# Expert-output staging and stores split into two column halves, with related changes to the routing-list and weight-ring waits

A Trainium2 kernel in raw Bass, reviewed for correctness before it was run.

## The reference

~~~python
import functools
import jax, jax.numpy as jnp
from jax import lax
import numpy as np
D_MODEL = 1024
BATCH = 1
SEQ = 512
DEPTH = 2
DEC_BATCH = 1
DEC_SEQ = 64
PAST_LEN = 256
CHUNK = 64
Q_BLOCK = 128
N_HEADS = 8
Q_LORA = 256
KV_LORA = 128
NOPE_DIM = 64
ROPE_DIM = 32
V_DIM = 64
QK_DIM = NOPE_DIM + ROPE_DIM
ATTN_W = N_HEADS * V_DIM
POOL_W = D_MODEL - ATTN_W
POOL_WINDOWS = (2, 4, 8, 16)
POOL_GROUPS = len(POOL_WINDOWS)
POOL_GC = POOL_W // POOL_GROUPS
POOL_HIST = max(POOL_WINDOWS) - 1
IN_W = Q_LORA + KV_LORA + ROPE_DIM + POOL_W
MIX_W = ATTN_W + POOL_W
D_FF = 128 * ((8 * D_MODEL // 3 + 127) // 128)
N_EXPERTS = 8
TOP_K = 2
D_EXPERT = D_FF // 2
N_DENSE = (DEPTH + 1) // 2
N_MOE = DEPTH // 2
ROPE_THETA = 10000.0
EPS = 1e-6
ATTN_SCALE = QK_DIM ** -0.5
NEG_INF = -1e30
kernel_name = 'hymba_mla_pool_stream_step'
def rms_norm(x, g):
    xf = x.astype(jnp.float32)
    y = xf * lax.rsqrt(jnp.mean(xf * xf, axis=-1, keepdims=True) + EPS)
    return (y * g.astype(jnp.float32)).astype(x.dtype)
def rope_tables(pos0, T):
    pos = jnp.arange(T, dtype=jnp.float32) + pos0
    inv = 1.0 / (ROPE_THETA ** (jnp.arange(0, ROPE_DIM, 2, dtype=jnp.float32) / ROPE_DIM))
    ang = pos[:, None] * inv[None, :]
    return jnp.cos(ang), jnp.sin(ang)
def apply_rope(x, cos, sin):
    extra = x.ndim - 3
    shp = (1, cos.shape[0]) + (1,) * extra + (cos.shape[1],)
    c = cos.reshape(shp)
    s = sin.reshape(shp)
    xf = x.astype(jnp.float32)
    half = ROPE_DIM // 2
    x1, x2 = xf[..., :half], xf[..., half:]
    return jnp.concatenate([x1 * c - x2 * s, x1 * s + x2 * c], axis=-1).astype(x.dtype)
def mla_queries(q_lat, p, cos, sin):
    B, T = q_lat.shape[:2]
    q = (rms_norm(q_lat, p['g_q_lat']) @ p['w_uq']).reshape(B, T, N_HEADS, QK_DIM)
    qn = rms_norm(q[..., :NOPE_DIM], p['g_qn_nope'])
    qr = apply_rope(rms_norm(q[..., NOPE_DIM:], p['g_qn_rope']), cos, sin)
    return qn, qr
def mla_cache_rows(kv_lat, kr_raw, p, cos, sin):
    ckv = rms_norm(kv_lat, p['g_kv_lat'])
    kr = apply_rope(rms_norm(kr_raw, p['g_kn_rope']), cos, sin)
    return ckv, kr
def mla_expand(ckv, p):
    B, S = ckv.shape[:2]
    kv = (ckv @ p['w_ukv']).reshape(B, S, N_HEADS, NOPE_DIM + V_DIM)
    kn = rms_norm(kv[..., :NOPE_DIM], p['g_kn_nope'])
    v = kv[..., NOPE_DIM:]
    return kn, v
def attend(qn, qr, kn, kr, v, mask):
    s = (jnp.einsum('bqhd,bkhd->bhqk', qn, kn).astype(jnp.float32)
         + jnp.einsum('bqhr,bkr->bhqk', qr, kr).astype(jnp.float32)) * ATTN_SCALE
    if mask is not None:
        s = jnp.where(mask[None, None], s, NEG_INF)
    prob = jax.nn.softmax(s, axis=-1).astype(v.dtype)
    return jnp.einsum('bhqk,bkhd->bqhd', prob, v)
def prompt_attention(qn, qr, kn, kr, v):
    B, T = qn.shape[:2]
    nb = T // Q_BLOCK
    qn_b = qn.reshape(B, nb, Q_BLOCK, N_HEADS, NOPE_DIM).transpose(1, 0, 2, 3, 4)
    qr_b = qr.reshape(B, nb, Q_BLOCK, N_HEADS, ROPE_DIM).transpose(1, 0, 2, 3, 4)
    key_chunk = jnp.arange(T) // CHUNK
    def block(args):
        qn_i, qr_i, i = args
        q_chunk = (i * Q_BLOCK + jnp.arange(Q_BLOCK)) // CHUNK
        mask = key_chunk[None, :] <= q_chunk[:, None]
        return attend(qn_i, qr_i, kn, kr, v, mask)
    out = lax.map(block, (qn_b, qr_b, jnp.arange(nb)))
    return out.transpose(1, 0, 2, 3, 4).reshape(B, T, ATTN_W)
def pool_mix(u, hist, pos0, w_pool, pool_scale):
    B, T = u.shape[:2]
    ext = jnp.concatenate([hist, u], axis=1)
    ef = ext.astype(jnp.float32)
    cs = jnp.concatenate([jnp.zeros((B, 1, POOL_W), jnp.float32), jnp.cumsum(ef, axis=1)], axis=1)
    pos = jnp.arange(T, dtype=jnp.float32) + pos0
    end = cs[:, POOL_HIST + 1:]
    parts = []
    for g, w in enumerate(POOL_WINDOWS):
        sl = slice(g * POOL_GC, (g + 1) * POOL_GC)
        start = POOL_HIST + 1 - w
        wsum = end[..., sl] - cs[:, start:start + T, sl]
        cnt = jnp.minimum(pos + 1.0, float(w))[None, :, None]
        parts.append(wsum / cnt - ef[:, POOL_HIST:, sl])
    d = jnp.concatenate(parts, axis=-1).astype(u.dtype).reshape(B, T, POOL_GROUPS, POOL_GC)
    y = jnp.einsum('btgc,gcd->btgd', d, w_pool).reshape(B, T, POOL_W) * pool_scale
    return y, ext[:, -POOL_HIST:]
def token_mixer(h, pos0, ckv_past, kr_past, pool_hist, p):
    B, T = h.shape[:2]
    z = h @ p['w_in']
    o1 = Q_LORA
    o2 = o1 + KV_LORA
    o3 = o2 + ROPE_DIM
    q_lat, kv_lat, kr_raw, u = z[..., :o1], z[..., o1:o2], z[..., o2:o3], z[..., o3:]
    cos, sin = rope_tables(pos0, T)
    qn, qr = mla_queries(q_lat, p, cos, sin)
    ckv_new, kr_new = mla_cache_rows(kv_lat, kr_raw, p, cos, sin)
    if ckv_past is None:
        kn, v = mla_expand(ckv_new, p)
        attn = prompt_attention(qn, qr, kn, kr_new, v)
        pool_hist = jnp.zeros((B, POOL_HIST, POOL_W), u.dtype)
    else:
        ckv_all = jnp.concatenate([ckv_past, ckv_new], axis=1)
        kr_all = jnp.concatenate([kr_past, kr_new], axis=1)
        kn, v = mla_expand(ckv_all, p)
        attn = attend(qn, qr, kn, kr_all, v, None).reshape(B, T, ATTN_W)
    pool_out, pool_new = pool_mix(u, pool_hist, pos0, p['w_pool'], p['pool_scale'])
    y = jnp.concatenate([attn, pool_out], axis=-1) @ p['w_out']
    return y, ckv_new, kr_new, pool_new
def swiglu(h, wg, wu, wd):
    return (jax.nn.silu(h @ wg) * (h @ wu)) @ wd
def moe_swiglu(h, w_router, b_router, wg, wu, wd):
    logits = (h @ w_router).astype(jnp.float32) + b_router.astype(jnp.float32)
    top_v, top_i = lax.top_k(logits, TOP_K)
    top_w = jax.nn.softmax(top_v, axis=-1)
    comb = jnp.sum(jax.nn.one_hot(top_i, N_EXPERTS, dtype=jnp.float32) * top_w[..., None],
                   axis=-2).astype(h.dtype)
    out = jnp.zeros_like(h)
    for e in range(N_EXPERTS):
        out = out + comb[..., e:e + 1] * swiglu(h, wg[e], wu[e], wd[e])
    return out
def trunk_layer(x, c, pos0, ckv_past, kr_past, pool_hist, p, ffn):
    mod = jax.nn.silu(c) @ p['w_ada'] + p['b_ada']
    sh1, sc1, g1, sh2, sc2, g2 = [m[:, None, :] for m in jnp.split(mod, 6, axis=-1)]
    h = rms_norm(x, p['g_mix']) * (1.0 + sc1) + sh1
    y, ckv_new, kr_new, pool_new = token_mixer(h, pos0, ckv_past, kr_past, pool_hist, p)
    x = x + g1 * y
    h = rms_norm(x, p['g_ffn']) * (1.0 + sc2) + sh2
    x = x + g2 * ffn(h)
    return x, ckv_new, kr_new, pool_new
def setup_inputs(seed: int = 0) -> dict:
    key = jax.random.key(seed)
    ks = jax.random.split(key, 31)
    f32 = jnp.float32
    D = D_MODEL
    def nrm(k, shape, scale=1.0):
        return jax.random.normal(k, shape, f32) * scale
    def gain(k, shape):
        return 1.0 + 0.05 * jax.random.normal(k, shape, f32)
    return {
        'x_prompt': nrm(ks[0], (BATCH, SEQ, D)),
        'x_sample': nrm(ks[1], (DEC_BATCH, DEC_SEQ, D)),
        'c_prompt': nrm(ks[2], (BATCH, D)),
        'c_sample': nrm(ks[3], (DEC_BATCH, D)),
        'cache_ckv': nrm(ks[4], (DEPTH, DEC_BATCH, PAST_LEN, KV_LORA)),
        'cache_krope': nrm(ks[5], (DEPTH, DEC_BATCH, PAST_LEN, ROPE_DIM)),
        'state_pool': nrm(ks[6], (DEPTH, DEC_BATCH, POOL_HIST, POOL_W)),
        'g_mix': gain(ks[7], (DEPTH, D)),
        'g_ffn': gain(ks[8], (DEPTH, D)),
        'w_ada': nrm(ks[9], (DEPTH, D, 6 * D), D ** -0.5),
        'b_ada': nrm(ks[10], (DEPTH, 6 * D), 0.02),
        'w_in': nrm(ks[11], (DEPTH, D, IN_W), D ** -0.5),
        'g_q_lat': gain(ks[12], (DEPTH, Q_LORA)),
        'g_kv_lat': gain(ks[13], (DEPTH, KV_LORA)),
        'w_uq': nrm(ks[14], (DEPTH, Q_LORA, N_HEADS * QK_DIM), Q_LORA ** -0.5),
        'w_ukv': nrm(ks[15], (DEPTH, KV_LORA, N_HEADS * (NOPE_DIM + V_DIM)), KV_LORA ** -0.5),
        'g_qn_nope': gain(ks[16], (DEPTH, NOPE_DIM)),
        'g_qn_rope': gain(ks[17], (DEPTH, ROPE_DIM)),
        'g_kn_nope': gain(ks[18], (DEPTH, NOPE_DIM)),
        'g_kn_rope': gain(ks[19], (DEPTH, ROPE_DIM)),
        'w_pool': nrm(ks[20], (DEPTH, POOL_GROUPS, POOL_GC, POOL_GC), POOL_GC ** -0.5),
        'pool_scale': gain(ks[21], (DEPTH, POOL_W)),
        'w_out': nrm(ks[22], (DEPTH, MIX_W, D), MIX_W ** -0.5),
        'w_ffn_gate': nrm(ks[23], (N_DENSE, D, D_FF), D ** -0.5),
        'w_ffn_up': nrm(ks[24], (N_DENSE, D, D_FF), D ** -0.5),
        'w_ffn_down': nrm(ks[25], (N_DENSE, D_FF, D), D_FF ** -0.5),
        'w_router': nrm(ks[26], (N_MOE, D, N_EXPERTS), D ** -0.5),
        'b_router': nrm(ks[27], (N_MOE, N_EXPERTS), 0.01),
        'w_exp_gate': nrm(ks[28], (N_MOE, N_EXPERTS, D, D_EXPERT), D ** -0.5),
        'w_exp_up': nrm(ks[29], (N_MOE, N_EXPERTS, D, D_EXPERT), D ** -0.5),
        'w_exp_down': nrm(ks[30], (N_MOE, N_EXPERTS, D_EXPERT, D), D_EXPERT ** -0.5),
    }
def reference(x_prompt, x_sample, c_prompt, c_sample, cache_ckv, cache_krope, state_pool,
              g_mix, g_ffn, w_ada, b_ada, w_in, g_q_lat, g_kv_lat, w_uq, w_ukv,
              g_qn_nope, g_qn_rope, g_kn_nope, g_kn_rope, w_pool, pool_scale, w_out,
              w_ffn_gate, w_ffn_up, w_ffn_down, w_router, b_router,
              w_exp_gate, w_exp_up, w_exp_down):
    xp, xs = x_prompt, x_sample
    ckv_p, kr_p, pool_p = [], [], []
    ckv_s, kr_s, pool_s = [], [], []
    for l in range(DEPTH):
        p = {
            'g_mix': g_mix[l], 'g_ffn': g_ffn[l], 'w_ada': w_ada[l], 'b_ada': b_ada[l],
            'w_in': w_in[l], 'g_q_lat': g_q_lat[l], 'g_kv_lat': g_kv_lat[l],
            'w_uq': w_uq[l], 'w_ukv': w_ukv[l],
            'g_qn_nope': g_qn_nope[l], 'g_qn_rope': g_qn_rope[l],
            'g_kn_nope': g_kn_nope[l], 'g_kn_rope': g_kn_rope[l],
            'w_pool': w_pool[l], 'pool_scale': pool_scale[l], 'w_out': w_out[l],
        }
        j = l // 2
        if l % 2 == 0:
            ffn = functools.partial(swiglu, wg=w_ffn_gate[j], wu=w_ffn_up[j], wd=w_ffn_down[j])
        else:
            ffn = functools.partial(moe_swiglu, w_router=w_router[j], b_router=b_router[j],
                                    wg=w_exp_gate[j], wu=w_exp_up[j], wd=w_exp_down[j])
        xp, a, b, cc = trunk_layer(xp, c_prompt, 0, None, None, None, p, ffn)
        xs, d, e, f = trunk_layer(xs, c_sample, PAST_LEN, cache_ckv[l], cache_krope[l],
                                  state_pool[l], p, ffn)
        ckv_p.append(a)
        kr_p.append(b)
        pool_p.append(cc)
        ckv_s.append(d)
        kr_s.append(e)
        pool_s.append(f)
    return (xp, xs,
            jnp.stack(ckv_p), jnp.stack(kr_p), jnp.stack(pool_p),
            jnp.stack(ckv_s), jnp.stack(kr_s), jnp.stack(pool_s))
_drawn_inputs = setup_inputs
def setup_inputs(seed=0):
    import zlib
    import numpy as np
    out = dict(_drawn_inputs(seed))
    spreads = {}
    factors = {'g_qn_rope': 8.0, 'b_router': 6.15, 'g_qn_nope': 2.926, 'g_kn_nope': 5.362}
    for name, (base, spread) in spreads.items():
        noise = np.random.default_rng([zlib.crc32(name.encode()), seed]).standard_normal(out[name].shape)
        drawn = base * np.exp(spread * noise) if base else spread * noise
        out[name] = __import__('jax').numpy.asarray(drawn.astype(out[name].dtype))
    for name, factor in factors.items():
        out[name] = (out[name] * factor).astype(out[name].dtype)
    return out
~~~

## The kernel before

This version passed the check below.

Parts that the change does not touch are left out, as marked.

~~~python
import math
from contextlib import ExitStack
import concourse.bass as bass
from concourse import mybir
ALU = mybir.AluOpType
ACT = mybir.ActivationFunctionType
F32 = mybir.dt.float32
U32 = mybir.dt.uint32
F32R = mybir.dt.float32r
AX = mybir.AxisListType
P = 128
D = 1024
KD = D // P
T_P, T_S = 512, 64
T = T_P + T_S
HALF = T // 2
DEPTH = 2
PAST = 256
CHUNK = 64
NH = 8
Q_LORA, KV_LORA = 256, 128
NOPE, ROPE, VD = 64, 32, 64
QK = NOPE + ROPE
LAT = Q_LORA + KV_LORA + ROPE
POOL_G = 4
HIST = 15
N_EXP = 8
F_EXP = 1408
KF = F_EXP // P
W_GU = (512, 512, 384)
W_DN = 512
GRP_T = 3
GRP = GRP_T * P
MAX_OVER = 2
REST = 32
LIST_T = GRP_T + 1
LIST = LIST_T * P
N_LIST = N_EXP + MAX_OVER + 1
MOE_SLOTS = 6
MOE_SLOT = 2048
V_END = 2 * 3 * MOE_SLOT
N_TURNS = (KF + 1) // 2
DENSE_UNITS = 2 * KF + 2 * KD
NORM_T = 96
NORM_N = T // NORM_T
N_DENSE_PARTS = 2
EPS = 1e-6
SCALE = QK ** -0.5
NEG = -1e30
TILES = [(t * P, min(P, T - t * P)) for t in range((T + P - 1) // P)]
KEYS = T_P + PAST + T_S
KTILES = [(t * P, min(P, KEYS - t * P)) for t in range((KEYS + P - 1) // P)]
NT, NKT = len(TILES), len(KTILES)
EXT = HIST + T_P + HIST + T_S
S_AT = HIST + T_P
SLOTS = 5
SLOT = 2 * KF * P
ADA_W = 256
ADA_PARTS = KD // 2
ADA_JOBS = 6 * DEPTH
EXP_N = KF + KD // 2
UNITS = [(i, h) for i in range(NT) for h in range(NH)]
MASKS = T_P // P
QKM = QK + MASKS
S_BUF, P_BUF, T_BUF = 3, 3, 2
OW_BUF = 3
O_PARTS = ((0, HALF), (HALF, T_P), (T_P, T))
O_TILES = (3, 4, 5)
POOL_LO_AT = [i + 1 if i < 4 else i + 2 for i in range(2 * POOL_G)]
O_LO_AT = (5, 10, 11)
O_LO = 11
TURN_AT = [u + sum(NH * i + NH < u for i in range(NT)) for u in range(len(UNITS))]
SPREAD_AT = [NH * i + NH + 1 + i if i < NT - 1 else len(UNITS) + NT - 1 for i in range(NT)]
TURNS = len(UNITS) + NT
EXPERT_UNITS = [(w, c, j) for c in range(3) for w in "gu" for j in range(2)]
EXPERT_UNITS += [("d", 0, 0), ("d", 0, 1), ("d", 1, 0), ("d", 1, 1), ("d", 0, 2), ("d", 1, 2)]
UNITS_G = len(EXPERT_UNITS)
# ... lines 78 to 80 left out
UNIT_COLS = [unit_rows(u)[0] * unit_rows(u)[1] for u in range(UNITS_G)]
UNIT_AT = [sum(UNIT_COLS[:u]) for u in range(UNITS_G)]
PAIR_AT = {5: 0, 7: 1, 9: 2, 11: 3, 13: 4, 14: 5}
ROWS_AT = {15: 0, 16: 1, 17: 2}
def ada_slot(n):
    return n % SLOTS if n < 2 * ADA_PARTS else 1 + n % 2 if n < 20 else 1 + n % 3 if n < 30 else 1 + (n + 1) % 4
CHUNKS = [("ada", n, ada_slot(n)) for n in range(2 * ADA_PARTS)]
# ... lines 88 to 92 left out
SLOT_OF = {(kind, n): s for kind, n, s in CHUNKS}
FILL_OF = {(kind, n): [x[2] for x in CHUNKS[:i + 1]].count(s) for i, (kind, n, s) in enumerate(CHUNKS)}
PREVIOUS = {(kind, n): next(((k, m) for k, m, r in reversed(CHUNKS[:i]) if r == s), None) for i, (kind, n, s) in enumerate(CHUNKS)}
EVENTS = [e for n in range(2 * ADA_PARTS, ADA_JOBS * ADA_PARTS)
          for e in ([("chunk", n), ("turn", n // ADA_PARTS)] if n % ADA_PARTS == ADA_PARTS - 1 else [("chunk", n)])]
PLACES = [("t", t) for t in range(NT)]
PLACES += [p for j in range(NT + NKT) for p in ([("q", j), ("r", j)] if j % 4 < 3 else [("q", j)])]
A_COST = [(2, 3, 4, 5, 4)[i] for i, _ in UNITS]
A_STEP = 0.95 * sum(A_COST) / sum(1 for _ in EVENTS[len(PLACES) - 3:])
# ... lines 102 to 106 left out
U_PARTS = [(0, KD)] + [(i, n) for i, halves in enumerate((2, 2, 1, 2, 1, 2, 1), 1) for n in [KD // halves] * halves]
U_AT = {j: (i, [p for p, _ in U_PARTS[:j]].count(i) * n, n) for j, (i, n) in enumerate(U_PARTS)}
U_COPIES = (1, 2, 1, 2, 1, 2, 1, 2)
DIFF_AT = {u: b for b, u in enumerate((8, 14, 20, 26))}
FIRST_A = next(n for (kind, n), at in zip(EVENTS, STEPS) if kind == "chunk" and at[0] == "a")
ADA_AT = {step: [e for e, at in zip(EVENTS, STEPS) if at == step] for step in STEPS}
PACK = (("cs", (2, NT, ROPE)), ("ptab", (POOL_G, 16)), ("glat", (DEPTH, 3)), ("pscale", (DEPTH, POOL_G)), ("iota8", (1, N_EXP)), ("before", (1, P)),
        ("econst", (4, N_EXP)), ("tok_id", (1, NT)), ("iota", (1, P)), ("grow", (DEPTH, 2, ROPE)), ("br", (1, N_EXP)),
        ("g96", (DEPTH, 2)))
PACK_AT = {name: sum(math.prod(q) for _, q in PACK[:i]) for i, (name, _) in enumerate(PACK)}
PACK_W = sum(math.prod(q) for _, q in PACK)
def build(nc, d, o):
    with ExitStack() as ctx:
        def sb(name, shape, dt=F32):
            return ctx.enter_context(nc.sbuf_tensor(name, shape, dt))
        def sem(name):
            return ctx.enter_context(nc.semaphore(name))
        PS = ctx.enter_context(nc.psum_tensor("PS", [P, 8, 512], F32))
# ... lines 125 to 172 left out
        def msb(name, shape, dt=F32):
            return mixer_only.enter_context(nc.sbuf_tensor(name, shape, dt))
# ... lines 175 to 177 left out
        V = work[:, NH * (T + KEYS):].rearrange("p (t n) -> p t n", t=NKT)
# ... lines 179 to 207 left out
        def osb(name, shape):
            return out_only.enter_context(nc.sbuf_tensor(name, shape, F32R))
# ... lines 210 to 214 left out
        def dsb(name, shape):
            return dense_only.enter_context(nc.sbuf_tensor(name, shape, F32R))
# ... lines 217 to 223 left out
        w_hi = sb("w_hi", [P, 3, MOE_SLOT], F32R)
        w_lo = sb("w_lo", [P, 3, MOE_SLOT], F32R)
        hg_hi = sb("hg_hi", [P, KD, GRP], F32R)
        hg_lo = sb("hg_lo", [P, KD, GRP], F32R)
        mt_hi = sb("mt_hi", [P, KF, GRP], F32R)
        mt_lo = sb("mt_lo", [P, KF, GRP], F32R)
        expert_ring = big[:, 0:MOE_SLOTS * MOE_SLOT].rearrange("p (s n) -> p s n", s=MOE_SLOTS)
        rest = big[:, MOE_SLOTS * MOE_SLOT:]
        mg = rest[:, 0:GRP_T * D].rearrange("p (b t n) -> p b t n", b=2, t=GRP_T)
        yg = rest[:, 0:GRP_T * D].rearrange("p (t n) -> p t n", t=GRP_T)
        hg = rest[:, GRP_T * D:2 * GRP_T * D].rearrange("p (t n) -> p t n", t=GRP_T)
        h_rows = big[:, SLOTS * SLOT - NT * D:SLOTS * SLOT].rearrange("p (t n) -> p t n", t=NT)
        back = big[:, 2 * MOE_SLOT:2 * MOE_SLOT + 2 * NT * P + 8 * D]
        weigh = back[:, 0:2 * NT * P].rearrange("p (t k n) -> p t k n", t=NT, k=2)
        found = back[:, 2 * NT * P:].rearrange("p (t k n) -> p t k n", t=4, k=2)
        ow_hi_done, ow_lo_done, oh_done, o_hi_done, o_lo_done = (
            sem("ow_hi_done"), sem("ow_lo_done"), sem("oh_done"), sem("o_hi_done"), sem("o_lo_done"))
        const_in, x_in = sem("const_in"), sem("x_in")
        past_in = sem("past_in")
# ... lines 243 to 272 left out
            sem("lg_done"), sem("top_done"), sem("tw_done"), sem("picked_done"), sem("rank_done"), sem("pos_done"), sem("tab_ready"))
        rows_T, rows_copied, rows_stored, scattered, list_in = (
            sem("rows_T"), sem("rows_copied"), sem("rows_stored"), sem("scattered"), sem("list_in"))
        wr_in, lg_copied, found0_done, list0_done, tok0_done = (
            sem("wr_in"), sem("lg_copied"), sem("found0_done"), sem("list0_done"), sem("tok0_done"))
        zero_set, y_cleared, first_in = sem("zero_set"), sem("y_cleared"), [sem(f"first_in{t}") for t in range(GRP_T)]
        gathered, gtok_done, g_T, g_hi, g_lo = sem("gathered"), sem("gtok_done"), sem("g_T"), sem("g_hi"), sem("g_lo")
        hi_done, lo_done, unit_done = sem("hi_done"), sem("lo_done"), sem("unit_done")
        rest_done = sem("rest_done")
        gsilu, gmid, m_T, m_hi, m_lo, y_copied, y_stored = (
            sem("gsilu"), sem("gmid"), sem("m_T"), sem("m_hi"), sem("m_lo"), sem("y_copied"), sem("y_stored"))
        back_in, weighed, back_T, added = [sem(f"back_in{t}") for t in range(NT)], sem("weighed"), sem("back_T"), sem("added")
        act_chain, dve_chain, pool_chain = sem("act_chain"), sem("dve_chain"), sem("pool_chain")
        PARTS = N_DENSE_PARTS
        row_dst = nc.dram_tensor("h_rows", (T, D), F32, kind="Internal").ap()
        y_dst = nc.dram_tensor("y_slots", ((N_LIST - 1) * LIST, D), F32, kind="Internal").ap()
        list_dst = nc.dram_tensor("slot_list", (N_LIST * LIST, 1), U32, kind="Internal").ap()
        def dense_buffers(g):
            return (dw3_hi, dw3_lo) if g == 2 else (dw_hi[:, g % 2, :], dw_lo[:, g % 2, :])
        def dense_half(u):
# ... lines 293 to 296 left out
        ROUNDS = [0, 1, 2, 2 + N_DENSE_PARTS, 3 + N_DENSE_PARTS]
        RMS_BANK = (4, 6, 6, 6)
        ROW_BANK, FIRST_BANK = (4, 2, 6, 4, 2), (6, 4, 6)
        U_BANK, Q_BANK, O_BANK, POOL_BANK = 6, (2, 0), (5, 6), (1, 2, 0, 7)
        QKT = NT + NKT
        CONSTS = 3
# ... lines 303 to 312 left out
        def _(sp):
# ... lines 314 to 356 left out
            for dst, src in ((bada, "b_ada"), (gmix, "g_norm")):
                sp.dma_start(dst[:], d[src]).then_inc(mod_in, 16)
            for n in range(3, 2 * ADA_PARTS):
                fill_ada(n)
# ... lines 361 to 403 left out
            def expert_unit(e, u, split):
                if split is not None:
                    sp.wait_ge(lo_done, split)
                    sp.wait_ge(rest_done, split - 1 if u != MOE_SLOTS and isinstance(split, int) else split)
                a, w = UNIT_AT[u], UNIT_COLS[u]
                if isinstance(e, int):
# ... lines 410 to 418 left out
                    sp.wait_ge(rows_stored, 16 * NT)
                    sp.wait_ge(first_in[GRP_T - 1], 16)
                for s_ in range(u * MOE_SLOT // SLOT, ((u + 1) * MOE_SLOT - 1) // SLOT + 1):
                    sp.wait_ge(*released(*[(k, n) for k, n, r in CHUNKS if r == s_][-1]))
                expert_unit(0, u, None)
            for e in range(N_EXP):
                for u in range(UNITS_G):
                    if e or u >= MOE_SLOTS:
                        expert_unit(e, u, e * UNITS_G + u - MOE_SLOTS + 1)
                    if e == 0 and u == 13:
                        sp.wait_ge(scattered, 16 * 2 * NT)
                        sp.dma_start(slot_tok[:], list_dst.rearrange("(g p) o -> p (g o)", p=P),
                                     allow_slow_non_contiguous=True).then_inc(list_in, 16)
            sp.wait_ge(tab_ready, 1)
            n_over = sp.value_load(tab[0:1, 12:13], min_val=0, max_val=MAX_OVER)
            for j in range(MAX_OVER):
                with sp.If(n_over > j):
                    e = sp.value_load(tab[0:1, 10 + j:11 + j], min_val=0, max_val=N_EXP - 1)
                    for u in range(UNITS_G):
                        expert_unit(e, u, (N_EXP + j) * UNITS_G + u - MOE_SLOTS + 1)
            for u in range(2):
                expert_unit(0, u, n_over * UNITS_G + N_EXP * UNITS_G + u - MOE_SLOTS + 1)
            for t, (at, n) in enumerate(TILES):
                sp.wait_ge(added, t + 1)
# ... lines 443 to 445 left out
        def _(pe):
# ... lines 447 to 501 left out
            def mixer(l):
# ... lines 503 to 604 left out
                U = len(UNITS)
# ... lines 606 to 795 left out
            def group(i):
# ... lines 797 to 816 left out
                with block(f"after_three{i}"):
                    pe.br(f"group{i + 1}" if i + 1 < N_EXP else "groups_done")
            def large_group(i, kind, tiles, rest):
                with block(f"{kind}{i}"):
                    at = group_tiles(i, kind, tiles, rest)
                    pe.br(f"after_{kind}{i}").branch_hint(at)
            def group_tiles(i, kind, tiles, rest):
# ... lines 824 to 828 left out
                def rest_unit(u):
# ... lines 830 to 833 left out
                    if w == "g" and j == 0:
                        pe.wait_ge(*((gsilu, i * 3 + c) if c else (y_copied, i * 2 + 1)))
                    if w == "u" and j == 0:
                        pe.wait_ge(*((gmid, i * 3 + c) if c else (y_copied, i * 2 + 2)))
                    if w == "d":
                        if j == 0:
                            pe.wait_ge(gmid if c else gsilu, i * 3 + 3)
                        if c == 0:
                            pe.wait_ge(m_lo, i * N_TURNS + 2 * j + 2)
                    pe.wait_ge(expert_full[u % MOE_SLOTS], (i * (UNITS_G // MOE_SLOTS) + u // MOE_SLOTS + 1) * 16)
                    src = mt_rest if w == "d" else hg_rest
                    last = KF - 1 if w == "d" else KD - 1
# ... lines 846 to 853 left out
                for u, (w, c, j) in enumerate(EXPERT_UNITS):
                    if u in PAIR_AT:
                        q = PAIR_AT[u]
                        pe.wait_ge(gmid, i * 3 + q // 2 + 1)
                        pe.wait_ge(*((m_lo, i * N_TURNS + q) if q else (g_lo, (i + 1) * GRP_T)))
                    if u in ROWS_AT:
                        if ROWS_AT[u] == 0:
                            pe.wait_ge(m_lo, (i + 1) * N_TURNS)
                        if ROWS_AT[u] == 0:
                            if kind == "one" and i + 1 < N_EXP:
# ... lines 864 to 866 left out
                        turn_group(i + 1, ROWS_AT[u])
                    pe.wait_ge(lo_done, i * UNITS_G + u + 1)
                    if w == "g" and j == 0:
                        pe.wait_ge(*((gsilu, i * 3 + c) if c else (y_copied, i * 2 + 1)))
                    if u == 2:
                        pe.wait_ge(g_lo, (i + 1) * GRP_T)
                    if w == "u" and j == 0:
                        pe.wait_ge(*((gmid, i * 3 + c) if c else (y_copied, i * 2 + 2)))
                    if w == "d":
                        if j == 0:
                            pe.wait_ge(gmid if c else gsilu, i * 3 + 3)
                        if c == 0:
                            pe.wait_ge(m_lo, i * N_TURNS + 2 * j + 2)
                    rows, cols = unit_rows(u)
                    a_hi, a_lo = (mt_hi, mt_lo) if w == "d" else (hg_hi, hg_lo)
                    last = KF - 1 if w == "d" else KD - 1
                    first_bank = 3 * (c if w == "d" else w == "u")
                    if rest and u in PAIR_AT and PAIR_AT[u] % 2 == 0:
                        pe.transpose(PS[:, 6, GRP:GRP + P], mg[:, PAIR_AT[u] // 2 % 2, GRP_T - 1, 0:P], ident[:])
                    def body(t):
                        if u == 0:
                            pe.wait_ge(g_lo, i * GRP_T + t + 1)
                        if u in PAIR_AT:
                            turned = turn_pair(t, PAIR_AT[u])
                            if t == 0:
                                turned.then_inc(m_T, 1)
                        for q in range(rows):
                            k = 4 * j + q
                            hi, lo = a_hi[:, k, t * P:(t + 1) * P], a_lo[:, k, t * P:(t + 1) * P]
                            W_hi, W_lo = w_hi[:, u % 3, q * cols:(q + 1) * cols], w_lo[:, u % 3, q * cols:(q + 1) * cols]
                            for r, (x_, w_) in enumerate(((hi, W_hi), (hi, W_lo), (lo, W_hi))):
                                mm = pe.matmul(PS[:, first_bank + t, 0:cols], x_, w_, start=(k == 0 and r == 0), stop=(k == last and r == 2))
                                if q == 0 and r == 0 and t == tiles - 1 and (not rest or u == UNITS_G - 1):
                                    mm.then_inc(rest_done, 1)
                        return mm
                    for t in range(tiles - 1, 0, -1):
                        body(t)
                    body(0).then_inc(unit_done, 1)
                    if rest and u < UNITS_G - 1:
                        if u == 0:
                            rest_unit(0)
                        rest_unit(u + 1).then_inc(rest_done, 1)
                return at if kind not in ("one", "over") else None
            def experts():
                turn_rows()
# ... lines 912 to 960 left out
        def _(act):
# ... lines 962 to 969 left out
            def split_dense(g):
# ... lines 971 to 974 left out
                if g != 2:
                    act.wait_ge(dense_unit, g + 1)
                act.copy(dense_buffers(g)[0][:, 0:w], ring[:, s_, a:a + w]).then_inc(dw_split_hi, 1)
            def split_h(k):
                act.wait_ge(h_sample, KD + k + 1)
                act.copy(h_hi[:, k, :], hT[:, k, :]).then_inc(h_split_hi, 1)
            def split_out(l, part):
                m, a = part // 2, part % 2
# ... lines 983 to 989 left out
                at = (m % 2) * D + (1 - a) * 4 * P
                act.copy(ow_hi[:, part % OW_BUF, :], ring[:, s_, at:at + 4 * P]).then_inc(ow_hi_done, 1)
            def squares(n):
                act.activation(idle[:], eps[:], ACT.Sqrt)
# ... lines 994 to 1029 left out
            def ada_rows(job):
                act.wait_ge(ada_done, ADA_PARTS * (job + 1))
                if job:
                    act.wait_ge(modT_done, job)
                act.copy(modrow[:], PS[:, 7, 0:ADA_W]).then_inc(row_done, 1)
            def ada_here(l, stage, i):
                if l == 0:
# ... lines 1037 to 1039 left out
            def mixer(l):
# ... lines 1041 to 1054 left out
                def pool_rows(i):
# ... lines 1056 to 1061 left out
                    if h == 0:
                        act.copy(uE[:, b, HIST:HIST + HALF], PS[:, U_BANK, 0:HALF]).then_inc(u_copied, 1)
                    else:
                        act.copy(uE[:, b, HIST + HALF:HIST + T_P], PS[:, U_BANK, 0:T_P - HALF]).then_inc(u_copied, 1)
                        act.copy(uE[:, b, S_AT + HIST:EXT], PS[:, U_BANK, T_P - HALF:HALF]).then_inc(u_copied, 1)
                pool_rows(0)
                for j in range(QKT):
# ... lines 1069 to 1076 left out
                    else:
                        act.activation(sq[0:n, j % 2, 0:512], PS[0:n, b0, :], ACT.Square).then_inc(qk_sq, 1)
                        act.copy(V[0:n, j - NT, :], PS[0:n, b0 + 1, :]).then_inc(v_copied, 1)
                    act.wait_ge(qk_sum, QKT * l + j + 1)
                    chain.step(act.activation(rst[0:n, j % 2, 0:8], stat[0:n, j % 2, 0:8], ACT.Sqrt, bias=eps[0:n, :], scale=1.0 / NOPE))
# ... lines 1082 to 1095 left out
                U = len(UNITS)
# ... lines 1097 to 1110 left out
                def heads_hi(q):
                    t0, t1 = O_PARTS[q]
                    act.wait_ge(o_copied, NT * l + O_TILES[q])
                    act.copy(o_hi[:, 0:4, t0:t1], hT[:, 0:4, t0:t1]).then_inc(o_hi_done, 1)
                act.wait_ge(s_done, U * (l + 1))
                for i in range(2 * POOL_G):
# ... lines 1117 to 1138 left out
            def ffn(l):
                for e in range(N_DENSE_PARTS):
                    for u in range(DENSE_UNITS):
# ... lines 1142 to 1153 left out
                        if 2 <= u <= 2 * KF and u % 2 == 0:
                            c = u // 2 - 1
                            act.wait_ge(mid_done, e * KF + c + 1)
                            act.copy(mid_hi[:, c, :], mid[:, c % 2, :]).then_inc(mid_split_hi, 1)
                        if u > 2 * KF and u % 2 == 0:
                            square_dense(e, (u - 2 * KF) // 2 - 1)
                act.activation(idle[:], eps[:], ACT.Sqrt)
                square_dense(N_DENSE_PARTS - 1, KD - 1)
            def split_unit(i, u):
                i, u = i + u // UNITS_G, u % UNITS_G
                act.wait_ge(expert_full[u % MOE_SLOTS], (i * (UNITS_G // MOE_SLOTS) + u // MOE_SLOTS + 1) * 16)
                if not isinstance(i, int) or i or u >= 3:
                    act.wait_ge(unit_done, i * UNITS_G + u - 2)
                w = UNIT_COLS[u]
                act.copy(w_hi[:, u % 3, 0:w], expert_ring[:, u % MOE_SLOTS, 0:w]).then_inc(hi_done, 1)
            def turned_group(i, t, bank=6):
                act.wait_ge(g_T, i * GRP_T + t + 1)
                if t == GRP_T - 1:
                    act.copy(hg_rest, PS[:, bank:bank + 2, :].rearrange("p b (k t) -> p (b k) t", k=4)[:, :, 0:REST])
                act.copy(hg_hi[:, :, t * P:(t + 1) * P], PS[:, bank:bank + 2, :].rearrange("p b (k t) -> p (b k) t", k=4)).then_inc(g_hi, 1)
            def group(i):
                n = act.value_load(tab[0:1, bass.ds(i, 1)], min_val=1, max_val=GRP_T + 2)
                def wide(op, s, *after):
                    with act.If(n > 1):
                        for a in after:
                            act.wait_ge(*a)
                        op(GRP_T).then_inc(s, 1)
                    with act.Else():
                        for a in after:
                            act.wait_ge(*a)
                        op(1).then_inc(s, 1)
                def result(c):
                    wide(lambda q: act.copy(yg[:, 0:q, c * W_DN:(c + 1) * W_DN], PS[:, 3 * c:3 * c + q, :]), y_copied, (unit_done, i * UNITS_G + 17 + c))
                for u in range(UNITS_G):
                    if u in PAIR_AT:
                        f, m = 2 * PAIR_AT[u], min(2, KF - 2 * PAIR_AT[u])
                        if f % 4 == 0:
                            act.wait_ge(m_T, i * N_TURNS + PAIR_AT[u] + 1)
                            act.copy(mt_rest[:, f:f + 4, :], PS[:, 6, GRP:GRP + P].rearrange("p (b t) -> p b t", b=4))
                        if m == 2 and PAIR_AT[u] == 4:
                            act.wait_ge(m_T, i * N_TURNS + PAIR_AT[u] + 1)
                            act.copy(mt_hi[:, f:f + 2, :], PS[:, 6:8, 0:GRP]).then_inc(m_hi, 1)
                        elif m == 2:
                            wide(lambda q: act.copy(mt_hi[:, f:f + 2, 0:q * P], PS[:, 6:8, 0:q * P]), m_hi, (m_T, i * N_TURNS + PAIR_AT[u] + 1))
                        else:
                            act.wait_ge(m_T, i * N_TURNS + PAIR_AT[u] + 1)
                            act.copy(mt_hi[:, f, :], PS[:, 6, 0:GRP]).then_inc(m_hi, 1)
                    if u == 17:
                        result(0)
                    if u in ROWS_AT:
                        turned_group(i + 1, ROWS_AT[u])
                    split_unit(i, u + 2)
                    if u < 12 and u % 4 == 2:
                        c = u // 4
                        cols = W_GU[c]
                        left = [[(y_stored, i * 16 * 5 + 16)], [], [(m_T, i * N_TURNS + 2)]][c]
                        wide(lambda q: act.activation(mg[:, c % 2, 0:q, 0:cols], PS[:, 0:q, 0:cols], ACT.Silu),
                             gsilu, *left, (unit_done, i * UNITS_G + u))
                    if u == 17:
                        result(1)
            def experts():
                act.wait_ge(lg_done, 1)
                act.copy(rstd[0:N_EXP, 0:HALF], PS[0:N_EXP, 0, 0:HALF]).then_inc(lg_copied, 1)
                for t, (at, n) in enumerate(TILES):
                    act.wait_ge(rows_T, t + 1)
                    b0 = ROW_BANK[t]
                    act.copy(h_rows[0:n, t, :].rearrange("p (b n) -> p b n", b=2), PS[0:n, b0:b0 + 2, :]).then_inc(rows_copied, 1)
                act.wait_ge(tw_done, 1)
                act.activation(tw[:, :, 1:2], tw[:, :, 0:1], ACT.Exp).then_inc(top_done, 1)
# ... lines 1223 to 1252 left out
        def _(dve):
# ... lines 1254 to 1313 left out
            def rotate(dst, src, tab, t, n, heads):
# ... lines 1315 to 1317 left out
                A, B = ropeA[0:n, 0:heads, :], ropeB[0:n, 0:heads, :]
# ... lines 1319 to 1323 left out
            def mixer(l):
# ... lines 1325 to 1387 left out
                U = len(UNITS)
# ... lines 1389 to 1395 left out
                def copy_probs(u):
# ... lines 1397 to 1402 left out
                    if i < 4:
                        w = (i + 1) * P
                        dve.tensor_copy(dst[:, 0:w], src[:, 0:w]).then_inc(pT_copied, 1)
                    else:
                        v = lambda b, n_, lo, hi: b[0:n_, lo * P:hi * P].rearrange("p (b t) -> p b t", t=P)[:, :, 0:n]
                        chain.step(dve.tensor_copy(v(dst, P, 0, 2), v(src, P, 0, 2)))
                        dve.tensor_copy(v(dst, T_S, 2, 3), v(src, T_S, 2, 3)).then_inc(pT_copied, 1)
                def reciprocals(i):
                    n = TILES[i][1]
# ... lines 1412 to 1418 left out
                def outputs_scale(i):
                    at, n = TILES[i]
                    dve.wait_ge(pT_done, TURNS * l + SPREAD_AT[i] + 1)
                    dve.wait_ge(pv_done, U * l + NH * (i + 1))
                    dve.tensor_copy(wide[:, :, 0:n], PS[:, S_BUF + SPREAD_AT[i] % T_BUF, :].rearrange("p (b t) -> p b t", b=4)[:, :, 0:n]).then_inc(pT_copied, 1)
                    dve.wait_ge(pT_copied, TURNS * l + SPREAD_AT[i] + 1)
                    dve.tensor_tensor(hT[:, 0:4, at:at + n], PS[:, O_BANK[i % 2], :].rearrange("p (b t) -> p b t", b=4)[:, :, 0:n],
                                      wide[:, :, 0:n], ALU.mult).then_inc(o_copied, 1)
                def split_out(part):
                    m, a = part // 2, part % 2
# ... lines 1429 to 1584 left out
            def split_unit(i, u):
                i, u = i + u // UNITS_G, u % UNITS_G
                dve.wait_ge(hi_done, i * UNITS_G + u + 1)
                w = UNIT_COLS[u]
                dve.tensor_tensor(w_lo[:, u % 3, 0:w], expert_ring[:, u % MOE_SLOTS, 0:w], w_hi[:, u % 3, 0:w].bitcast(F32),
# ... lines 1590 to 1594 left out
            def group(i):
                n = dve.value_load(tab[0:1, bass.ds(i, 1)], min_val=1, max_val=GRP_T + 2)
                def wide(op, s, *after):
                    with dve.If(n > 1):
                        for a in after:
# ... lines 1600 to 1605 left out
                for u in range(UNITS_G):
# ... lines 1607 to 1611 left out
                    if u in PAIR_AT:
                        f, m = 2 * PAIR_AT[u], min(2, KF - 2 * PAIR_AT[u])
                        if m == 2 and PAIR_AT[u] == 4:
                            dve.wait_ge(m_hi, i * N_TURNS + PAIR_AT[u] + 1)
                            dve.tensor_tensor(mt_lo[:, f:f + 2, :], PS[:, 6:8, 0:GRP], mt_hi[:, f:f + 2, :].bitcast(F32), ALU.subtract).then_inc(m_lo, 1)
                        elif m == 2:
                            wide(lambda q: dve.tensor_tensor(mt_lo[:, f:f + 2, 0:q * P], PS[:, 6:8, 0:q * P], mt_hi[:, f:f + 2, 0:q * P].bitcast(F32),
                                                             ALU.subtract), m_lo, (m_hi, i * N_TURNS + PAIR_AT[u] + 1))
                        else:
                            dve.wait_ge(m_hi, i * N_TURNS + PAIR_AT[u] + 1)
                            dve.tensor_tensor(mt_lo[:, f, :], PS[:, 6, 0:GRP], mt_hi[:, f, :].bitcast(F32), ALU.subtract).then_inc(m_lo, 1)
                    if u in ROWS_AT:
                        turned_group(i + 1, ROWS_AT[u])
                    split_unit(i, u + 2)
            def experts():
# ... lines 1627 to 1629 left out
                dve.wait_ge(out_sem, 16 * 6 * DEPTH)
                dve.memset(picked[:, NT, 0:1], 0.0).then_inc(y_copied, 2)
                dve.wait_ge(tab_ready, 1)
                for t in range(GRP_T):
# ... lines 1634 to 1711 left out
        def _(pool):
# ... lines 1713 to 1730 left out
            def windows(l):
                pool.wait_ge(setup, l + 1)
                pool.wait_ge(past_in, 64 * (l + 1))
                for b in range(POOL_G):
# ... lines 1735 to 1738 left out
                    for i in range(b + 1):
                        dst = win[:, (b + b - i) % 2, :]
                        step = 1 << i
                        lo = 2 * step - 1
                        chain.step(pool.tensor_tensor(dst[:, lo:EXT], src[:, lo:EXT], src[:, lo - step:EXT - step], ALU.add))
                        chain.sync()
                        src = dst
                    pool.tensor_tensor(src[:, HIST:HIST + 16], src[:, HIST:HIST + 16], ptab[:, b, :], ALU.mult).then_inc(win_done, 1)
            def rope_keys(l):
                for j in range(NKT):
                    n = KTILES[j][1]
                    jj = j + NT
                    pool.wait_ge(qk_T, 2 * (QKT * l + jj - 1))
                    rows = tok[0:n, jj % 2, :].rearrange("p (h c) -> p h c", h=NH)
                    pool.tensor_copy(rows[:, :, NOPE:QK], kr[0:n, j:j + 1, :].to_broadcast([n, NH, ROPE])).then_inc(krc_done, 1)
            pool.memset(zeros[:], 0.0).then_inc(zero_set, 1)
            pool.memset(slot_tok[:], 2 * T).then_inc(zero_set, 1)
            pool.wait_ge(zero_set, 2)
            pool.dma_start(list_dst.rearrange("(p g) o -> p (g o)", p=P), slot_tok[:]).then_inc(y_stored, 16)
            for l in range(DEPTH):
                norm(2 * l)
                if l == 0:
                    pool.wait_ge(const_in, 16 * CONSTS)
                tables(l)
                rope_keys(l)
                windows(l)
                norm(2 * l + 1)
            pool.wait_ge(rows_T, NT)
            pool.wait_ge(rows_stored, 16 * NT)
            for t in range(GRP_T):
                pool.wait_ge(tok0_done, t + 1)
                pool.indirect_dma_start(hg[:, t, :], None, row_dst, bass.IndirectOffsetOnAxis(group_tok[:, t:t + 1], 0)).then_inc(first_in[t], 16)
            pool.wait_ge(y_cleared, 16)
            pool.wait_ge(y_stored, 16)
            pool.wait_ge(pos_done, 1)
            pool.wait_ge(unit_done, 1)
            for k in range(2):
                for t, (at, n) in enumerate(TILES):
                    pool.indirect_dma_start(list_dst, bass.IndirectOffsetOnAxis(pos[0:n, k, t:t + 1], 0), tok_u[0:n, t:t + 1],
                                            None).then_inc(scattered, 16)
            def gather(i):
                last = pool.value_load(tab[0:1, bass.ds(i + 16, 1)], min_val=GRP_T - 1, max_val=LIST_T * N_LIST - 1)
                pool.tensor_copy(group_tok[:, 0:GRP_T - 1], slot_tok[:, bass.ds(i * LIST_T, GRP_T - 1)]).then_inc(gtok_done, 1)
                pool.tensor_copy(group_tok[:, GRP_T - 1:GRP_T], slot_tok[:, bass.ds(last, 1)]).then_inc(gtok_done, 1)
                pool.wait_ge(gtok_done, 2 * i)
                n = pool.value_load(tab[0:1, bass.ds(i - 1, 1)], min_val=1, max_val=GRP_T + 2)
                for t in range(GRP_T):
                    pool.indirect_dma_start(hg[:, t, :], None, row_dst, bass.IndirectOffsetOnAxis(group_tok[:, t:t + 1], 0), bounds_check=T - 1,
                                            oob_is_err=False).then_inc(gathered, 16)
                return n
            pool.wait_ge(list_in, 16)
            pool.wait_ge(tab_ready, 1)
            with pool.Fori(0, pool.value_load(tab[0:1, 13:14], min_val=N_EXP, max_val=N_EXP + MAX_OVER)) as i:
                pool.wait_ge(g_T, (i + 1) * GRP_T)
                n = gather(i + 1)
                dst = y_dst.rearrange("(g t p) n -> g p t n", t=LIST_T, p=P)[bass.ds(i, 1)].rearrange("a p t n -> (a p) t n")
                dst_rest = dst[0:REST, GRP_T, :].rearrange("p (c b n) -> b p c n", c=2, b=4)
                with pool.If(n > 1):
                    pool.wait_ge(y_copied, i * 2 + 4)
                    pool.dma_start(dst[:, 0:GRP_T, :], yg).then_inc(y_stored, 16)
                with pool.Else():
                    pool.wait_ge(y_copied, i * 2 + 4)
                    pool.dma_start(dst[:, 0:1, :], yg[:, 0:1, :]).then_inc(y_stored, 16)
                for b in range(4):
                    pool.dma_start(dst_rest[b], yg[b * REST:(b + 1) * REST, GRP_T - 1, :].rearrange("p (c n) -> p c n", c=2)[:, :, 0:P]).then_inc(y_stored, 16)
            groups = pool.value_load(tab[0:1, 13:14], min_val=N_EXP, max_val=N_EXP + MAX_OVER)
            pool.wait_ge(y_stored, groups * 80 + 16)
            pool.value_load(tab[0:1, bass.ds(groups - 1, 1)], min_val=1, max_val=GRP_T + 2)
            for t, (at, n) in enumerate(TILES):
                if t >= 4:
                    pool.wait_ge(back_T, t - 3)
                for k in range(2):
                    pool.indirect_dma_start(found[0:n, t % 4, k, :], None, y_dst, bass.IndirectOffsetOnAxis(pos[0:n, k, t:t + 1], 0)
                                            ).then_inc(back_in[t], 16)
def constants():
    import numpy as np
# ... lines 1815 to 1824 left out
    iota8 = np.tile(np.arange(N_EXP, dtype=np.float32), (P, 1))
# ... lines 1826 to 1828 left out
    econst = np.tile(np.stack([e, LIST * e, N_EXP - 1 - e, LIST_T * e + GRP_T - 1]).astype(np.float32), (P, 1, 1))
# ... lines 1830 to 1835 left out
    mask = np.concatenate([np.tile(mask_q, NH), np.tile(mask_k, NH)], 1).astype(np.float32)
    return {"chunk_mask": mask, "before": before, "econst": econst, "tok_id": tok_id, "tok_u": tok_id.astype(np.uint32),
            "iota": np.tile(p[None, :] + 1.0, (P, 1)).astype(np.float32),
            "ident": np.eye(P, dtype=np.float32), "cs": cs, "ptab": ptab, "iota8": iota8}
def kernel(**inp):
# ... lines 1841 to 1873 left out
    arrays = {
# ... lines 1875 to 1879 left out
        "w_router": np.tile(a["w_router"][0].reshape(KD, P, N_EXP).transpose(1, 0, 2), (1, 1, P // N_EXP)),
# ... lines 1881 to 1896 left out
    consts.update(glat=np.concatenate([cols(a["g_q_lat"]), cols(a["g_kv_lat"])], 1).transpose(2, 0, 1), g96=g96,
                  grow=np.tile(np.stack([a["g_qn_rope"], a["g_kn_rope"]], 1)[None], (P, 1, 1, 1)),
                  pscale=cols(a["pool_scale"]).transpose(2, 0, 1), br=np.tile(a["b_router"][0][None], (P, 1)))
# ... lines 1900 to 1904 left out
    d = {k[3:]: nc.dram_tensor(k, v.shape, mybir.dt.from_np(v.dtype), kind="ExternalInput").ap() for k, v in arrays.items()}
    o = {k: nc.dram_tensor(f"out_{k}", s, F32, kind="ExternalOutput").ap() for k, s in outs.items()}
# ... lines 1907 to 1912 left out
    C = np.ascontiguousarray
# ... lines 1914 to 1916 left out
~~~

## The change

Expert outputs are now staged directly in the two halves of `mg` instead of an overlaid `yg` view. Each 512-column half can be stored as soon as it is copied out of PSUM, and the next group's first SiLU waits only for the half it overwrites. `y_stored` becomes one semaphore per half, and the initial list clear gets its own `list_cleared`. The token scatter and list reload are allowed to start earlier. Groups without a remainder tile release the weight-ring loader with a single `rest_done` increment of a whole group's units.

~~~diff
--- before.py
+++ after.py
@@ -229,9 +229,8 @@
         mt_lo = sb("mt_lo", [P, KF, GRP], F32R)
         expert_ring = big[:, 0:MOE_SLOTS * MOE_SLOT].rearrange("p (s n) -> p s n", s=MOE_SLOTS)
         rest = big[:, MOE_SLOTS * MOE_SLOT:]
         mg = rest[:, 0:GRP_T * D].rearrange("p (b t n) -> p b t n", b=2, t=GRP_T)
-        yg = rest[:, 0:GRP_T * D].rearrange("p (t n) -> p t n", t=GRP_T)
         hg = rest[:, GRP_T * D:2 * GRP_T * D].rearrange("p (t n) -> p t n", t=GRP_T)
         h_rows = big[:, SLOTS * SLOT - NT * D:SLOTS * SLOT].rearrange("p (t n) -> p t n", t=NT)
         back = big[:, 2 * MOE_SLOT:2 * MOE_SLOT + 2 * NT * P + 8 * D]
         weigh = back[:, 0:2 * NT * P].rearrange("p (t k n) -> p t k n", t=NT, k=2)
@@ -278,10 +277,11 @@
         zero_set, y_cleared, first_in = sem("zero_set"), sem("y_cleared"), [sem(f"first_in{t}") for t in range(GRP_T)]
         gathered, gtok_done, g_T, g_hi, g_lo = sem("gathered"), sem("gtok_done"), sem("g_T"), sem("g_hi"), sem("g_lo")
         hi_done, lo_done, unit_done = sem("hi_done"), sem("lo_done"), sem("unit_done")
         rest_done = sem("rest_done")
-        gsilu, gmid, m_T, m_hi, m_lo, y_copied, y_stored = (
-            sem("gsilu"), sem("gmid"), sem("m_T"), sem("m_hi"), sem("m_lo"), sem("y_copied"), sem("y_stored"))
+        gsilu, gmid, m_T, m_hi, m_lo, y_copied, list_cleared = (
+            sem("gsilu"), sem("gmid"), sem("m_T"), sem("m_hi"), sem("m_lo"), sem("y_copied"), sem("list_cleared"))
+        y_stored = [sem("y_stored0"), sem("y_stored1")]
         back_in, weighed, back_T, added = [sem(f"back_in{t}") for t in range(NT)], sem("weighed"), sem("back_T"), sem("added")
         act_chain, dve_chain, pool_chain = sem("act_chain"), sem("dve_chain"), sem("pool_chain")
         PARTS = N_DENSE_PARTS
         row_dst = nc.dram_tensor("h_rows", (T, D), F32, kind="Internal").ap()
@@ -424,9 +424,9 @@
             for e in range(N_EXP):
                 for u in range(UNITS_G):
                     if e or u >= MOE_SLOTS:
                         expert_unit(e, u, e * UNITS_G + u - MOE_SLOTS + 1)
-                    if e == 0 and u == 13:
+                    if e == 0 and u == 11:
                         sp.wait_ge(scattered, 16 * 2 * NT)
                         sp.dma_start(slot_tok[:], list_dst.rearrange("(g p) o -> p (g o)", p=P),
                                      allow_slow_non_contiguous=True).then_inc(list_in, 16)
             sp.wait_ge(tab_ready, 1)
@@ -895,10 +895,13 @@
                             hi, lo = a_hi[:, k, t * P:(t + 1) * P], a_lo[:, k, t * P:(t + 1) * P]
                             W_hi, W_lo = w_hi[:, u % 3, q * cols:(q + 1) * cols], w_lo[:, u % 3, q * cols:(q + 1) * cols]
                             for r, (x_, w_) in enumerate(((hi, W_hi), (hi, W_lo), (lo, W_hi))):
                                 mm = pe.matmul(PS[:, first_bank + t, 0:cols], x_, w_, start=(k == 0 and r == 0), stop=(k == last and r == 2))
-                                if q == 0 and r == 0 and t == tiles - 1 and (not rest or u == UNITS_G - 1):
-                                    mm.then_inc(rest_done, 1)
+                                if q == 0 and r == 0 and t == tiles - 1:
+                                    if not rest and u == 0:
+                                        mm.then_inc(rest_done, UNITS_G)
+                                    if rest and u == UNITS_G - 1:
+                                        mm.then_inc(rest_done, 1)
                         return mm
                     for t in range(tiles - 1, 0, -1):
                         body(t)
                     body(0).then_inc(unit_done, 1)
@@ -1182,9 +1185,9 @@
                         for a in after:
                             act.wait_ge(*a)
                         op(1).then_inc(s, 1)
                 def result(c):
-                    wide(lambda q: act.copy(yg[:, 0:q, c * W_DN:(c + 1) * W_DN], PS[:, 3 * c:3 * c + q, :]), y_copied, (unit_done, i * UNITS_G + 17 + c))
+                    wide(lambda q: act.copy(mg[:, c, 0:q, :], PS[:, 3 * c:3 * c + q, :]), y_copied, (unit_done, i * UNITS_G + 17 + c))
                 for u in range(UNITS_G):
                     if u in PAIR_AT:
                         f, m = 2 * PAIR_AT[u], min(2, KF - 2 * PAIR_AT[u])
                         if f % 4 == 0:
@@ -1205,9 +1208,9 @@
                     split_unit(i, u + 2)
                     if u < 12 and u % 4 == 2:
                         c = u // 4
                         cols = W_GU[c]
-                        left = [[(y_stored, i * 16 * 5 + 16)], [], [(m_T, i * N_TURNS + 2)]][c]
+                        left = [(m_T, i * N_TURNS + 2)] if c == 2 else [(y_stored[c], i * 16 * 5)] if not isinstance(i, int) or i else []
                         wide(lambda q: act.activation(mg[:, c % 2, 0:q, 0:cols], PS[:, 0:q, 0:cols], ACT.Silu),
                              gsilu, *left, (unit_done, i * UNITS_G + u))
                     if u == 17:
                         result(1)
@@ -1753,9 +1756,9 @@
                     pool.tensor_copy(rows[:, :, NOPE:QK], kr[0:n, j:j + 1, :].to_broadcast([n, NH, ROPE])).then_inc(krc_done, 1)
             pool.memset(zeros[:], 0.0).then_inc(zero_set, 1)
             pool.memset(slot_tok[:], 2 * T).then_inc(zero_set, 1)
             pool.wait_ge(zero_set, 2)
-            pool.dma_start(list_dst.rearrange("(p g) o -> p (g o)", p=P), slot_tok[:]).then_inc(y_stored, 16)
+            pool.dma_start(list_dst.rearrange("(p g) o -> p (g o)", p=P), slot_tok[:]).then_inc(list_cleared, 16)
             for l in range(DEPTH):
                 norm(2 * l)
                 if l == 0:
                     pool.wait_ge(const_in, 16 * CONSTS)
@@ -1768,11 +1771,10 @@
             for t in range(GRP_T):
                 pool.wait_ge(tok0_done, t + 1)
                 pool.indirect_dma_start(hg[:, t, :], None, row_dst, bass.IndirectOffsetOnAxis(group_tok[:, t:t + 1], 0)).then_inc(first_in[t], 16)
             pool.wait_ge(y_cleared, 16)
-            pool.wait_ge(y_stored, 16)
+            pool.wait_ge(list_cleared, 16)
             pool.wait_ge(pos_done, 1)
-            pool.wait_ge(unit_done, 1)
             for k in range(2):
                 for t, (at, n) in enumerate(TILES):
                     pool.indirect_dma_start(list_dst, bass.IndirectOffsetOnAxis(pos[0:n, k, t:t + 1], 0), tok_u[0:n, t:t + 1],
                                             None).then_inc(scattered, 16)
@@ -1791,19 +1793,21 @@
             with pool.Fori(0, pool.value_load(tab[0:1, 13:14], min_val=N_EXP, max_val=N_EXP + MAX_OVER)) as i:
                 pool.wait_ge(g_T, (i + 1) * GRP_T)
                 n = gather(i + 1)
                 dst = y_dst.rearrange("(g t p) n -> g p t n", t=LIST_T, p=P)[bass.ds(i, 1)].rearrange("a p t n -> (a p) t n")
-                dst_rest = dst[0:REST, GRP_T, :].rearrange("p (c b n) -> b p c n", c=2, b=4)
-                with pool.If(n > 1):
-                    pool.wait_ge(y_copied, i * 2 + 4)
-                    pool.dma_start(dst[:, 0:GRP_T, :], yg).then_inc(y_stored, 16)
-                with pool.Else():
-                    pool.wait_ge(y_copied, i * 2 + 4)
-                    pool.dma_start(dst[:, 0:1, :], yg[:, 0:1, :]).then_inc(y_stored, 16)
-                for b in range(4):
-                    pool.dma_start(dst_rest[b], yg[b * REST:(b + 1) * REST, GRP_T - 1, :].rearrange("p (c n) -> p c n", c=2)[:, :, 0:P]).then_inc(y_stored, 16)
+                for c in range(2):
+                    half = dst[:, :, c * W_DN:(c + 1) * W_DN]
+                    with pool.If(n > 1):
+                        pool.wait_ge(y_copied, i * 2 + c + 3)
+                        pool.dma_start(half[:, 0:GRP_T, :], mg[:, c]).then_inc(y_stored[c], 16)
+                    with pool.Else():
+                        pool.wait_ge(y_copied, i * 2 + c + 3)
+                        pool.dma_start(half[:, 0:1, :], mg[:, c, 0:1, :]).then_inc(y_stored[c], 16)
+                    for b in range(4):
+                        pool.dma_start(half[0:REST, GRP_T, b * P:(b + 1) * P], mg[b * REST:(b + 1) * REST, c, GRP_T - 1, 0:P]).then_inc(y_stored[c], 16)
             groups = pool.value_load(tab[0:1, 13:14], min_val=N_EXP, max_val=N_EXP + MAX_OVER)
-            pool.wait_ge(y_stored, groups * 80 + 16)
+            for c in range(2):
+                pool.wait_ge(y_stored[c], groups * 80)
             pool.value_load(tab[0:1, bass.ds(groups - 1, 1)], min_val=1, max_val=GRP_T + 2)
             for t, (at, n) in enumerate(TILES):
                 if t >= 4:
                     pool.wait_ge(back_T, t - 3)
~~~

## The check

The check is the build for the chip, then a run in the instruction-level simulator with its race detector on. The run must end, and the outputs must be finite and agree with the reference within bounds. The ways it can end:

A. it passes
B. a data race: two accesses to the same memory (SBUF, PSUM or DRAM) that nothing orders, a PSUM bank conflict among them
C. a semaphore race: a wait that different increments can meet, or an increment or clear that is not ordered with a wait and can change what the wait sees
D. deadlock or hang: instructions wait on each other for ever, whether the build finds the cycle, the simulator stops, or the run times out
E. NaN or inf turns up in an output or on the way
F. wrong values: finite, but they differ from the reference by more than the check allows
G. a read of memory that was never written or still holds another tile's data, or an access out of bounds
H. the build refuses the kernel: no space, an operand or instruction that the hardware rules do not allow, or a check of the builder such as low-precision accumulation
I. the chip stops the program with an error

## The review, before the run

**Staging memory.** `mg` is `(b=2, t=3, n=512)` over `rest[:, 0:3072]`, so half 0 is columns 0:1536 and half 1 is 1536:3072. `result(c)` writes only `mg[:, c]`.
- Half 0 last holds gate chunk 2. PE reads it in pairs 4 and 5, at units 13 and 14. `result(0)` waits `unit_done` for i*18+17, after unit 16. Safe.
- Half 1 holds chunk 1, read by pairs 2 and 3 at units 9 and 11. `result(1)` waits i*18+18. Safe.

**Reuse while stores are in flight.** SiLU chunk 0 of group i waits `y_stored[0]` >= 80i, and chunk 1 waits `y_stored[1]` >= 80i. Chunk 2 reuses half 0 behind the chunk 0 wait and the `m_T` wait. DVE's product follows `gsilu`, and both `result` copies come later in ACT order. Group 0 has no earlier store. The `h_rows` data under `mg` is ordered by `rows_stored`, the first gather, `g_T` and unit 0.

**Counts.** Each trip gives each half one main store in either branch plus four remainder stores, which is 5*16 = 80. The final wait is `groups * 80` per half. No group-i store can increment before ACT passes its group-i wait, because that store needs `result`.

`y_copied` starts at 2 from the DVE memset and gains one per half. Half c is ready at 2i+c+3, which is exactly the new wait. PE's 2i+1 and 2i+2 waits are unchanged.

**Shapes and addresses.** `half[:, 0:GRP_T, :]` and `mg[:, c]` are both [128,3,512]. The remainder is [32,128] on both sides, at column c*512+b*128, as the old rearrange gave. The two halves interleave in DRAM without sharing an element. The old remainder stores interleaved columns in flight the same way.

**`rest_done`.** A non-remainder group adds 18 on its first matmul of unit 0, the same total as before. A remainder group adds 17 from `rest_unit(u + 1)` and one at unit 17.
- The count entering group i is therefore 18i, and a jump never exceeds 18(i+1).
- If the next group has a remainder, its unit 6 load needs 18(i+1)+1, which only its own `rest_unit(1)` can supply.
- In a non-remainder group PE reads `w_hi` and `w_lo`, not the ring. `lo_done` alone protects the slot.
- An increment above one on a compute instruction is already used in `then_inc(y_copied, 2)`.

**Earlier list reload.** SP now blocks on `scattered` after unit 11 instead of 13, so units 12 onward wait behind it. The scatter needs `rows_T`, `rows_stored`, `tok0_done`, `y_cleared`, `list_cleared` and `pos_done`. Nothing shown makes these depend on unit 12. Unit 11 itself needs `lo_done` 6, which needs only PE units 0 to 2. The list is first needed by PE at unit 15. No cycle found.

**Removed `unit_done` wait.** Scatters read `pos` and `tok_u` and write `list_dst`. `pos_done` covers `pos`, and `list_cleared` covers both the DRAM clear and the later overwrite of `slot_tok`. `tok_u` must be covered by `const_in` or by the routing chain; its load is not shown. This is the place that deserves the least trust.

**Uninitialised reads.** A one-tile group still stores tile 2 of each half. For half 0 that is now `big` columns 13312:13440 instead of 14336:14464. The range lies in the old weight ring (`SLOTS * SLOT` = 14080) and under `h_rows`. The copied rows are `dst[0:REST, GRP_T, ...]`, which no token of a one-tile group should be gathering.

**End reuse.** `found` overlaps `mg[:, 0]`, and Pool waits for both halves before gathering into it.

**Numerics and build.** The values and dtypes are the same as before. Two more semaphores are used. A leftover use of `yg` or scalar `y_stored` in omitted lines would stop the build, but none is visible.

Chances: A 86%, B 4%, C 2%, D 3%, E 1%, F 1%, G 1%, H 2%, I 0%.

Forecast: A.

## The result

The version passed the check. It also gave the right result on a Trainium2 chip.

## Why

The run passed, so the waits held for its inputs. No earlier try and no run with a part left out is shown, so the reasons below come from the code.

**Half 1 under the next group's SiLU.** Before the change, chunk 0 waited for all stores and chunk 1 needed no wait: `left = [[(y_stored, i * 16 * 5 + 16)], [], ...][c]`. Now chunk 0 waits only for half 0, and chunk 1 has its own wait, `[(y_stored[c], i * 16 * 5)]`. Keeping the empty list for chunk 1 would have let ACT write `mg[:, 1]` while the previous group's stores still read it (not run). Chunk 2 writes half 0 again, later in ACT's order than the chunk 0 wait and after `(m_T, i * N_TURNS + 2)`.

**Copying results over the activations.** `result(0)` writes half 0, which last held chunk 2. PE turns chunk 2 in pairs 4 and 5, at units 13 and 14. `result(0)` waits for `unit_done` of i*18+17, so unit 16 is done. `result(1)` writes half 1, turned at units 9 and 11, after i*18+18.

**Store counts.** A trip issues, per half, one main store in either branch and four remainder stores: 5 × 16 = 80. Group i's stores need group i's `result`, and that follows ACT's wait for 80i. At that wait only the stores of groups 0 to i-1 can have counted, so 80i means all of them have landed.

One shared semaphore could not have told the halves apart. The Trainium skill, page "DMA: Bandwidth & Descriptors", states that DMA completion is not first-in, first-out, and that two DMAs in flight on one semaphore can fill each other's count.

The list clear's 16 moved to `list_cleared`, and both `+16` terms went with it. Had one stayed, that wait would have asked for 16 more than its half's stores supply (not run).

**Store after copy.** `y_copied` starts at 2 from DVE's memset. `result(0)` of group i brings it to 2i+3 and `result(1)` to 2i+4, which is `i * 2 + c + 3`. Using 2i+3 for both halves would have let half 1 be stored before its copy (not run).

**`rest_done`.** A group without a remainder adds 18 on its first matmul; a group with one adds 17 from `rest_unit(u + 1)` and one at unit 17. Every group enters at 18i. An early jump to 18(i+1) cannot free a slot too soon, because `sp.wait_ge(lo_done, split)` still holds the loader until the split has read the ring. A remainder group's unit 6 needs one count beyond its entry value, and only its own `rest_unit(1)` gives that.

**Earlier list reload.** The loads of units up to 11 are issued before SP waits on `scattered`. The scatter no longer waits for `unit_done`. Its printed waits name the turned and stored rows, the first tokens, the two clears and the positions. None of these visibly needs unit 12.

**End of the groups.** `found` covers `big` columns 5376 to 13568 and overlaps half 0 from 12288. Pool waits `y_stored[c]` for both halves before it gathers.

**Not settled.** The producers of `rows_T`, `rows_stored`, `tok0_done`, `y_cleared`, `pos_done` and `tok_u` are left out, so for those only the pass speaks. The routing of the run is not shown, so it is unknown which of the one-tile, remainder and overflow paths were taken. Nothing shows whether the change made the kernel faster.

## On a chip

The result states that this version was also right on a Trainium2 chip, so correct values there are not open for that run. Other DMA timings and other routings remain open: the code takes different branches on `n` and `n_over`, and the Trainium skill, page "DMA: Bandwidth & Descriptors", says that completions are not FIFO per issuing engine.

## The review in hindsight

The forecast was right. The deciding step was the count argument: "No group-i store can increment before ACT passes its group-i wait, because that store needs `result`". With 80 per half and trip, it makes each of ACT's `y_stored[c]` waits exact.

One step was incomplete. The review wrote "Unit 11 itself needs `lo_done` 6, which needs only PE units 0 to 2". `expert_unit` has a second wait, `sp.wait_ge(rest_done, split - 1 ...)`, which for unit 11 asks for `rest_done` 5.

If the first group has a remainder, that count comes from `rest_unit(5)`, issued after PE's unit 4. Unit 4 in turn waits for `gsilu` of chunk 0. None of these visibly needs the list or unit 12, so the conclusion "No cycle found" stands, but the path that closes it is longer than the one written down.

The place named as least trusted, the load of `tok_u` after the removed `unit_done` wait, rested on lines left out; the pass answers it for this run.

## What to carry to other kernels

When one wait over a whole buffer is split into waits per part, look for later writers that had no wait because the old one covered them, and check that each still comes after a wait for the part it writes. Keep a separate semaphore for each part whose DMAs can be in flight together, and recount the start value, the amount per trip in every branch, and each wait. When a semaphore is raised early in one jump, find the other wait that still protects the memory. When a blocking wait moves earlier in a loader's queue, follow every wait of the loads before it, not only the first.
